# A change to a kernel

A Trainium2 kernel in raw Bass. Each change is traced through the code before it is run; then its result is given, and at the end why.

## The inputs

From the reference program:

~~~python
D_MODEL = 1024
BATCH = 1
SEQ = 512
DEPTH = 2
N_A_LAYERS = DEPTH // 2
N_B_LAYERS = DEPTH - N_A_LAYERS
SSM_GROUP = 16
SSM_GROUPS = D_MODEL // SSM_GROUP
SSM_STATE = 64
SSM_CHUNK = 128
DT_MIN = 1e-3
DT_MAX = 1e-1
HEAD_DIM = 64
N_HEADS = D_MODEL // HEAD_DIM
N_KV_HEADS = N_HEADS // 4
GQA_GROUP = N_HEADS // N_KV_HEADS
WINDOW = 128
ATTN_BLOCK = 128
ROPE_THETA = 500000.0
ROT_DIM = HEAD_DIM // 4
D_FF = 4 * D_MODEL
PLE_DIM = 256
RMS_EPS = 1e-6
NEG_INF = -1e30
RET_HEADS = 8
RET_DK = 64
RET_DV = 128
RET_CHUNK = 128
CONV_W = 1024
CONV_K = 3
MLA_HEADS = 8
MLA_NOPE = 128
MLA_ROPE = 64
MLA_DV = 128
Q_LORA = 384
KV_LORA = 256
ROPE_BASE = 10000.0
EPS = 1e-6
N_EVEN = (DEPTH + 1) // 2
N_ODD = DEPTH // 2
RET_QK = RET_HEADS * RET_DK
RET_V = RET_HEADS * RET_DV
EVEN_SPLITS = (RET_QK, RET_QK, RET_V, RET_V, CONV_W, CONV_W, CONV_W, CONV_W)
EVEN_IN = sum(EVEN_SPLITS)
EVEN_MIX = RET_V + CONV_W
MLA_QK = MLA_NOPE + MLA_ROPE
MLA_V = MLA_HEADS * MLA_DV
def setup_inputs(seed=0):
    out = dict(first_inputs(seed))
    for name, value in second_inputs(seed + 1).items():
        if name != "x":
            out[name + "_2"] = value
    return out
def setup_inputs(seed=0):
    import zlib
    import numpy as np
    out = dict(_drawn_inputs(seed))
    spreads = {}
    factors = {'norm_mix': 3.442,
     'ssm_lambda_re': 8.0,
     'kv_norm': 5.161,
     'attn_sinks': 3.323,
     'norm_ple': 8.0,
     'post_norm_2': 2.852,
     'even_conv_b_2': 8.0,
     'ret_gn_2': 5.016,
     'q_a_norm_2': 8.0,
     'kv_a_norm_2': 4.708}
    for name, (base, spread) in spreads.items():
        noise = np.random.default_rng([zlib.crc32(name.encode()), seed]).standard_normal(out[name].shape)
        drawn = base * np.exp(spread * noise) if base else spread * noise
        out[name] = __import__('jax').numpy.asarray(drawn.astype(out[name].dtype))
    for name, factor in factors.items():
        out[name] = (out[name] * factor).astype(out[name].dtype)
    return out
~~~

## The kernel

This version passes the check below. Parts that the changes do not touch are left out, as marked.

~~~python
from contextlib import ExitStack
import numpy as np
import concourse.bass as bass
from concourse import mybir
F32 = mybir.dt.float32
FR = mybir.dt.float32r
I32 = mybir.dt.int32
ALU = mybir.AluOpType
ACT = mybir.ActivationFunctionType
AX_X = mybir.AxisListType.X
P = 128
TOK = 512
D = 1024
KT = D // P
# ... lines 15 to 18 left out
NEG = -1e30
GR, GH, NST = 64, 16, 64
ST = P // GH
# ... lines 22 to 27 left out
HD, NKV, GQA, WIN = 64, 4, 4, 128
NB = TOK // P
RH, RDK = 8, 64
MH, MN, MR = 8, 128, 64
QL, KL = 384, 256
RING = 4
# ... lines 34 to 46 left out
S0, SEG0, OUT0, NSTR, SEGS = {}, {}, {}, {}, {}
# ... lines 48 to 80 left out
class Chain:
    def __init__(self, eng, sem):
        self.eng, self.sem, self.n, self.at = eng, sem, 0, None
    def now(self):
        return self.n if self.at is None else self.n + self.at[0] * self.at[1]
    def link(self, ins):
        ins.then_inc(self.sem, 1)
        self.n += 1
        self.eng.wait_ge(self.sem, self.now())
    def each(self, i, per):
        self.at, self.first = (i, per), self.n
    def done(self, count):
        assert self.n - self.first == self.at[1], (self.n - self.first, self.at[1])
        self.n, self.at = self.first + self.at[1] * count, None
def program(nc, a):
    with ExitStack() as top:
        def sem(name):
            return top.enter_context(nc.semaphore(name))
        def area(stack, name, shape, dt=F32):
            return stack.enter_context(nc.sbuf_tensor(name, shape, dt))
        ps = top.enter_context(nc.psum_tensor("ps", [P, 8, 512], F32))
        NRM, SX, SY, SZ = 4, 5, 6, 7
# ... lines 103 to 106 left out
        with ExitStack() as s5:
# ... lines 108 to 121 left out
            T = area(s5, "T", [P, 2, ST * GH, GR // 2])
# ... lines 123 to 146 left out
        ev = area(main, "ev", [P, 2, TOK])
        sg = area(main, "sg", [P, TOK])
        sq = area(main, "sq", [P, TOK])
        acc = area(main, "acc", [P, TOK])
        std = area(main, "std", [P, TOK])
        rstd = area(main, "rstd", [P, TOK])
        cols = area(main, "cols", [P, 64])
# ... lines 154 to 156 left out
        with ExitStack() as st:
# ... lines 158 to 177 left out
            with ExitStack() as st2:
                ybuf = area(st2, "ybuf", [P, KT, TOK])
        with ExitStack() as st2:
            for k in ("C",):
# ... lines 182 to 185 left out
        with ExitStack() as st:
            qn = area(st, "qn", [P, MH, TOK])
            kn = area(st, "kn", [P, MH, TOK])
# ... lines 189 to 191 left out
            v3 = area(st, "v3", [P, NB, D])
# ... lines 193 to 198 left out
        ybuf3 = sg3
# ... lines 200 to 202 left out
        seg_done = sem("seg_done")
        evac = sem("evac")
        x_hi = sem("x_hi")
        x_lo = sem("x_lo")
        to_act = sem("to_act")
        to_dve = sem("to_dve")
        ssq_ready = sem("ssq_ready")
        sq_used = sem("sq_used")
        sq_made = sem("sq_made")
# ... lines 212 to 217 stand in the diff
        vt_ps = sem("vt_ps")
        vt_done = sem("vt_done")
        silu_done = sem("silu_done")
        dve_ch, act_ch = sem("dve_ch"), sem("act_ch")
        in_cst, in_lam, in_bc, in_x, in_d = sem("in_cst"), sem("in_lam"), sem("in_bc"), sem("in_x"), sem("in_d")
        in_h, in_p, in_pos, in_k = sem("in_h"), sem("in_p"), sem("in_pos"), sem("in_k")
# ... lines 224 to 237 left out
        def C(name):
            return cst[:, CC[name]]
        def gain(name, m):
            return gp[:, GC[name].start + m:GC[name].start + m + 1]
        eps = C("eps")
# ... lines 243 to 245 left out
        U3 = MH * NB
        MSCALE = float(MN + MR) ** -0.5
# ... lines 248 to 250 left out
        def over(x, axis, n):
# ... lines 252 to 254 left out
            return x.to_broadcast(shape)
        def by_group(x):
            return x.rearrange("p (g h) -> p g h", h=GH)
        def matrices(eng, ch, out, tr, pw, pi, first, x, z, gs, op):
            def pws(p):
                return over(p[:, first:first + ST, gs].rearrange("p r g -> p g r"), 3, GH)
# ... lines 261 to 277 left out
        features = ps[:, SY:SZ + 1, :].rearrange("p b (t s c) -> p s c (b t)", t=ST // 2, s=2)
        def by_token(x):
            return x.rearrange("p (c t) -> p c t", t=ST)
        def stats(un, k):
            return cols[:, 8 * (un % SLOTS1) + 2 * k:8 * (un % SLOTS1) + 2 * k + 2]
        def pair_stats(pair, k):
            s0 = 2 * pair % SLOTS1
# ... lines 285 to 290 stand in the diff
        @block.sync
        def _(sp):
            sp.dma_start(lam[:, :, :], a["lam"]).then_inc(in_lam, 16)
            sp.dma_start(cst[:, :], a["cst"]).then_inc(in_cst, 16)
            sp.dma_start(gp[:, :], a["gp"]).then_inc(in_cst, 16)
            sp.dma_start(gch[:, :], a["gch"]).then_inc(in_d, 16)
            sp.dma_start(blk[:, :], a["blk"]).then_inc(in_d, 16)
# ... lines 298 to 304 left out
            def change_over(dst, src, done):
                for b in range(2):
                    sp.dma_start(dst[64 * b:64 * b + 64, :], src[64 - 64 * b:128 - 64 * b, :]).then_inc(done, 16)
# ... lines 308 to 329 left out
            sp.wait_ge(seg_done, SEG0["glu"])
# ... lines 331 to 341 left out
        def _(pool):
            def clear(first, last):
                for lag in range(first, last):
                    done = nc.gpsimd.memset(T[:, lag // ST, GH * (lag % ST):GH * (lag % ST + 1), :], 0.0)
# ... lines 346 to 360 left out
                nc.gpsimd.tensor_tensor(X["P"][1][:, k, :], p_raw[:, k, :], X["P"][0][:, k, :].bitcast(F32), ALU.subtract).then_inc(x_lo, 1)
# ... lines 362 to 368 left out
        def _(act):
            ch = Chain(act, act_ch)
            got = [0]
            nrm = [0]
            xs = [0]
            def split_strip(t, seg, slot=None, turn=None):
# ... lines 375 to 377 left out
                if not isinstance(seg, int) or seg > 0:
                    act.wait_ge(seg_done, seg)
# ... lines 380 to 387 left out
            def answer(ins):
                ins.then_inc(to_dve, 1)
# ... lines 390 to 392 left out
            def high(dst, m, src, scale=None):
                if scale is None:
                    nc.scalar.activation(X[dst][0][:, m, :], src, ACT.Copy).then_inc(x_hi, 1)
                else:
                    nc.scalar.activation(X[dst][0][:, m, :], src, ACT.Copy, scale=scale).then_inc(x_hi, 1)
                xs[0] += 1
            def root(n, bias=eps):
                nrm[0] += 1
                act.wait_ge(nrm_ps, nrm[0])
                nc.scalar.activation(std[:, :], ps[:, NRM, :], ACT.Sqrt, bias=bias, scale=1.0 / n).then_inc(nrm_std, 1)
# ... lines 403 to 409 left out
            nc.scalar.activation(tab[:, 8, :], tab[:, 7, :], ACT.Sin, bias=C("halfpi"), scale=-1.0).then_inc(tabs, 1)
            act.wait_ge(in_x, 16)
            nc.scalar.activation(S[:, :, :], u[:, :, :], ACT.Square).then_inc(sq_x, 1)
# ... lines 413 to 418 left out
            def rotations(q):
# ... lines 420 to 423 left out
                nc.scalar.activation(Wc[:, gs, :], Wc[:, gs, :], ACT.Sin, bias=C("halfpi"), scale=-2 * PI_IN).then_inc(w_ready, 1)
# ... lines 425 to 427 left out
            nc.scalar.activation(ssum[:, 1, :], ssum[:, 0, :], ACT.Sqrt, bias=eps, scale=1.0 / D).then_inc(std_x, 1)
# ... lines 429 to 491 left out
            for m in range(KT):
# ... lines 493 to 495 left out
                act.wait_ge(seg_done, SEG0["glu"] + 2 * m + 1)
# ... lines 497 to 500 left out
            def mlp(layer):
                root(D)
                for kind, c in (("up", 0), ("up", 1), ("down", 0), ("up", 2), ("down", 1), ("up", 3), ("down", 2), ("down", 3)):
                    name = f"{kind}{layer}_{c}"
                    if kind == "up":
                        dst = X[HIDDEN[layer][c % 2]][0]
                        with act.Fori(0, 8 // RING) as i:
                            for j in range(RING):
                                ahead_loop(name, i, j)
                                act.wait_ge(evac, OUT0[name] + RING * i + j + 1)
                                nc.scalar.activation(sg[:, :], ev[:, 0, :], ACT.Square)
                                nc.scalar.activation(dst[:, RING * i + j, :], ev[:, 0, :], ACT.Square).then_inc(x_hi, 1)
# ... lines 513 to 517 left out
                    else:
                        for m in range(KT):
                            ahead(name, m)
                            act.wait_ge(evac, OUT0[name] + m + 1)
                            high("B", m, h[:, m, :], gain(f"ple{layer}", m))
                            answer(nc.scalar.activation(sq[:, :], h[:, m, :], ACT.Square))
            def gate(layer):
                ahead(f"gate{layer}", 0)
                root(D)
                for m in range(KT):
# ... lines 528 to 531 left out
                    act.wait_ge(evac, OUT0[f"gate{layer}"] + m + 1)
# ... lines 533 to 540 left out
                if layer == 1:
                    act.wait_ge(seg_done, SEG0["even"])
                    for m in range(KT):
                        nc.scalar.activation(hsq[:, m, :], h[:, m, :], ACT.Square).then_inc(hsq_made, 1)
            mlp(0)
            gate(0)
            act.wait_ge(seg_done, SEG0["kv"])
# ... lines 548 to 557 left out
            for j in range(2):
                act.wait_ge(vt_ps, j + 1)
                nc.scalar.copy(v1[:, :, j * P:(j + 1) * P], ps[:, NRM, :].rearrange("p (n d) -> p n d", n=NB)).then_inc(vt_done, 1)
            act.dma_start(sq[:, :], a["p"][1, :, 0, :]).then_inc(in_p, 16)
            act.dma_start(acc[:, :], a["p"][1, :, 1, :]).then_inc(in_p, 16)
            def exp1(pair):
                asked()
                for un in (2 * pair, 2 * pair + 1):
                    for n in range(2):
                        last = nc.scalar.activation(sm1[:, un % SLOTS1, n, :], sm1[:, un % SLOTS1, n, :], ACT.Exp, bias=stats(un, NG)[:, n:n + 1],
                                                    scale=float(HD) ** -0.5, accum_out=stats(un, SUM)[:, n:n + 1])
# ... lines 569 to 595 left out
            for m in range(KT):
                ahead("wo", m)
                act.wait_ge(evac, OUT0["wo"] + m + 1)
# ... lines 599 to 608 left out
            act.wait_ge(nrm_ps, nrm[0])
            nc.scalar.activation(sq[:, :], ps[:, SX, :], ACT.Sqrt, bias=eps, scale=1.0 / D).then_inc(nrm_std, 1)
            for l in range(2, 8):
                ahead("even", l)
            def value(n, dst, m, bank=SZ):
                act.wait_ge(vt_ps, n + 1)
                nc.scalar.copy(dst[:, :, m * P:(m + 1) * P], ps[:, bank, :].rearrange("p (n d) -> p n d", n=NB)).then_inc(vt_done, 1)
# ... lines 616 to 620 left out
            for m in range(8):
                ahead("even", 16 + m)
                act.wait_ge(evac, E0 + 16 + m + 1)
                nc.scalar.activation(sgr[:, m, :], ev[:, m % 2, :], ACT.Silu).then_inc(silu_done, 1)
            def head_squares(hh):
                act.wait_ge(r_ps, hh + 1)
                nc.scalar.activation(sq[:, :], ps[:, (SZ, SY)[hh % 2], :], ACT.Square).then_inc(ssq_ready, 1)
            for t in range(8):
# ... lines 629 to 633 left out
                if t % 2:
                    root(P)
# ... lines 636 to 638 left out
                answer(nc.scalar.activation(cy[:, :], cu[:, 0:TOK], ACT.Identity, bias=gain("cb", t), scale=gain("cw", t)))
                if t % 2:
                    act.wait_ge(r_out, 2 * jp + 1)
                    root(P)
                ahead("even", 24 + 4 * t + 3)
                act.wait_ge(evac, E0 + 24 + 4 * t + 4)
                answer(nc.scalar.activation(sg[:, :], ev[:, 0, :], ACT.Silu))
                asked()
                high("A", t, cy[:, :])
            act.wait_ge(seg_done, SEG0["eout"])
# ... lines 649 to 662 stand in the diff
                asked()
                high("A", m, h[:, m, :], gain("pre1", m))
                if m >= 2:
                    act.wait_ge(sq_used, m - 1)
                nc.scalar.activation(squares[m % 2][:, :], h[:, m, :], ACT.Square).then_inc(sq_made, 1)
            root(D)
            O0 = OUT0["odd"]
            for m in range(5):
# ... lines 671 to 678 stand in the diff
            root(KL)
            for l in range(NSTR["kvb"]):
                ahead("kvb", l)
            for m in range(8):
                value(10 + m, v3, m, (SZ, NRM)[m % 2])
            def exp3(un):
                n, q0 = (un % NB + 1) * P, 8 * (un % SLOTS)
                asked()
                answer(nc.scalar.activation(sm3[:, un % SLOTS, 0:n], sm3[:, un % SLOTS, 0:n], ACT.Exp, bias=cols[:, q0 + 1:q0 + 2],
                                            scale=MSCALE, accum_out=cols[:, q0 + 2:q0 + 3]))
            def gates(m):
                act.wait_ge(evac, OUT0["mgate"] + m + 1)
# ... lines 691 to 693 left out
            for un in range(U3):
                n = (un % NB + 1) * P
# ... lines 696 to 698 left out
                nc.scalar.copy(ev[:, un % 2, 0:n], ps[:, 2 + un % 2, 0:n]).then_inc(pt_ready, 1)
                if un % NB == 0 and un:
                    gates(un // NB - 1)
                if un % NB == 1 and un > NB:
                    act.wait_ge(o_out, un // NB)
                    high("C", un // NB - 1, sg[:, :])
                if un % NB == 2:
                    ahead("mgate", un // NB)
# ... lines 707 to 713 stand in the diff
            nrm = [0]
            def product(slot, k, bank, xh, xl, first, last):
                w = slice(k * P, (k + 1) * P)
                out = ps[:, bank, :]
                nc.tensor.matmul(out, whi[:, slot, w], xh, start=first, stop=False)
                nc.tensor.matmul(out, whi[:, slot, w], xl, start=False, stop=False)
                return nc.tensor.matmul(out, wlo[:, slot, w], xh, start=False, stop=last)
            def short_strip(name, l, per, k_tiles, x, xt, x0=0, banks=None):
                slot = (S0[name] + l) % RING
                pe.wait_ge(lo_ready, S0[name] + l + 1)
                for q in range(per):
                    o = OUT0[name] + per * l + q
# ... lines 726 to 731 left out
                    last.then_inc(seg_done, 1)
            pe.wait_ge(in_d, 32)
            pe.wait_ge(in_cst, 32)
            def transpose_inputs(sl):
                pe.wait_ge(e_ready, sl + 1)
                for half in range(2):
                    if sl:
                        pe.wait_ge(et_sb, 2 * sl - 1 + half)
                    for g in range(4):
                        last = nc.tensor.transpose(ps[:, 2 + half, g * P:(g + 1) * P], E[:, sl % 2, 4 * half + g, :], C("ident"))
# ... lines 742 to 788 left out
                    last = nc.tensor.transpose(ps[:, SY + t // 4, t % 4 * P:(t % 4 + 1) * P], yt[:, pair % 2, t, :, :].rearrange("p g h -> p (g h)"), C("ident"))
# ... lines 790 to 800 left out
            def strip(name, l, j, x, xt, step=1, each=None):
                slot, bank = (S0[name] + j) % RING, (OUT0[name] + j) % RING
                pe.wait_ge(lo_ready, S0[name] + l + 1)
                pe.wait_ge(evac, OUT0[name] + l - RING + 1)
# ... lines 805 to 810 left out
                last.then_inc(seg_done, 1)
            def first_strips(name, n, x, xt, step=1, each=None):
                pe.wait_ge(lo_ready, S0[name] + n)
                pe.wait_ge(evac, OUT0[name] + n - RING)
                for k in range(KT):
                    pe.wait_ge(x_lo, xt + step * k + 1)
                    for l in range(n):
                        last = product((S0[name] + l) % RING, k, (OUT0[name] + l) % RING, X[x][0][:, k, :], X[x][1][:, k, :], k == 0, k == KT - 1)
                        if k == KT - 1:
                            last.then_inc(seg_done, 1)
                    if each is not None:
                        each(k)
            def strip_part(name, l, part, x, bank=NRM, ahead=0):
                slot = (S0[name] + l) % RING
                if part == 0:
                    pe.wait_ge(lo_ready, S0[name] + l + 1)
                    pe.wait_ge(evac, OUT0[name] + l - ahead)
                for k in (2 * part, 2 * part + 1):
                    last = product(slot, k, bank, X[x][0][:, k, :], X[x][1][:, k, :], k == 0, k == KT - 1)
                if part == 3:
                    last.then_inc(seg_done, 1)
            def add_squares(k):
                pe.wait_ge(sq_made, k + 1)
                last = nc.tensor.matmul(ps[:, NRM, :], C("ones"), squares[k % 2][:, :], start=(k == 0), stop=(k == KT - 1))
                last.then_inc(sq_used if k < KT - 1 else nrm_ps, 1)
# ... lines 836 to 845 left out
            def norm(src=None, bank=NRM):
                nrm[0] += 1
                pe.wait_ge(ssq_ready, nrm[0])
                nc.tensor.matmul(ps[:, bank, :], C("ones"), acc[:, :] if src is None else src, start=True, stop=True).then_inc(nrm_ps, 1)
            def mlp(layer):
                for kind, c in (("up", 0), ("up", 1), ("down", 0), ("up", 2), ("down", 1), ("up", 3), ("down", 2), ("down", 3)):
                    if kind == "up":
                        strips(f"up{layer}_{c}", MLP_IN[layer], XT[f"mlp{layer}"], between=None if c else norm)
# ... lines 854 to 859 stand in the diff
                for k in range(n):
                    last = nc.tensor.transpose(ps[:, bank, k * P:(k + 1) * P], src[:, k * P:(k + 1) * P], C("ident"))
                return last
            short_strip("proj0", 1, 4, 2, "P", XT["p0"])
            strips("glu", "B", XT["y"], n=16)
            mlp(0)
            first_strips("kv", 3, "A", XT["kvq"])
            norm()
            strip("kv", 3, 3, "A", XT["kvq"])
            strip("q", 0, 0, "C", XT["kvq"] + 8)
            pe.wait_ge(evac, OUT0["q"] + 1)
            partners(0, "perm1", kv1[:, 0, :], SX)
            partners(1, "perm1", kv1[:, 1, :], SY)
# ... lines 873 to 876 left out
            partners(2, "perm1", q1[:, 0, :], SZ)
            pe.wait_ge(vt_done, 2)
            def query_half(m, half, part):
                if 2 * half + part == 0 and m >= 2:
                    pe.wait_ge(rope_done, 3 + m - 2)
                strip_part("q", m, 2 * half + part, "C", QB[m % 2], 1)
            def query_partners(m):
                pe.wait_ge(evac, OUT0["q"] + m + 1)
# ... lines 885 to 915 left out
            def out_part(l, k):
# ... lines 917 to 923 left out
                if k == KT - 1:
                    last.then_inc(seg_done, 1)
# ... lines 926 to 953 left out
                        last = nc.tensor.transpose(ps[:, 2 + un % 2, k * P:(k + 1) * P], sm1[:, un % SLOTS1, k // 2, k % 2 * P:(k % 2 + 1) * P], C("ident"))
# ... lines 955 to 977 left out
            nc.tensor.matmul(ps[:, SX, :], C("ones"), acc[:, :], start=True, stop=True).then_inc(nrm_ps, 1)
            for l in range(3, 8):
                even(l)
            for m in range(8):
# ... lines 982 to 985 left out
                if m:
                    pe.wait_ge(evac, OUT0["even"] + 8 + m)
                    if m > 1:
                        pe.wait_ge(vt_done, 2 + m - 1)
                    transposes(ev[:, (m - 1) % 2, :], SZ).then_inc(vt_ps, 1)
            pe.wait_ge(evac, OUT0["even"] + 16)
            pe.wait_ge(vt_done, 2 + 7)
            transposes(ev[:, 1, :], SZ).then_inc(vt_ps, 1)
# ... lines 994 to 1017 left out
            def ret_out(jp, b):
# ... lines 1019 to 1021 left out
                for n in range(NB):
                    cc = slice(n * P, (n + 1) * P)
                    nc.tensor.matmul(ps[:, (SZ, SY)[b], cc], v2[:, n, hh * P:(hh + 1) * P], ev[:, 1, cc], start=(n == 0), stop=False)
                for n in range(1, NB):
                    cc = slice(n * P, (n + 1) * P)
                    last = nc.tensor.matmul(ps[:, (SZ, SY)[b], cc], acc[r, cc], q2[r, jp, cc], start=False, stop=(n == NB - 1))
                last.then_inc(r_ps, 1)
            for l in range(32):
# ... lines 1030 to 1037 left out
                elif l % 8 == 4:
                    norm(sq[:, :])
                    ret_out(jp, 1)
                elif l % 8 == 5:
                    norm(sq[:, :])
            with pe.Fori(0, 2) as i:
                for j in range(8):
                    slot, bank = (S0["eout"] + j) % RING, (OUT0["eout"] + j // 2) % RING
                    pe.wait_ge(lo_ready, S0["eout"] + j + 1 + 8 * i)
                    if j % 2 == 0:
                        pe.wait_ge(evac, OUT0["eout"] + j // 2 - RING + 1 + 4 * i)
                    x, xt = ("A", XT["conv"]) if j % 2 == 0 else ("C", XT["ret"])
                    for k in range(KT):
                        if j < 2:
# ... lines 1052 to 1058 stand in the diff
                if l == 2:
                    pe.wait_ge(evac, OUT0["odd"] + 1)
                    partners(18, "perm2", kr, SX)
            norm()
            for l in range(NSTR["qb"]):
                short_strip("qb", l, 2, 3, "L", XT["lat"])
            norm()
            for l in range(NSTR["kvb"]):
                short_strip("kvb", l, 4, 2, "L", XT["lat"], 3)
                pe.wait_ge(evac, OUT0["kvb"])
# ... lines 1069 to 1071 left out
            for m in range(8):
                pe.wait_ge(evac, OUT0["kvb"] + 8 + m + 1)
# ... lines 1074 to 1077 left out
                transposes(sm3[:, m % SLOTS, :], (SZ, NRM)[m % 2]).then_inc(vt_ps, 1)
            pe.wait_ge(evac, OUT0["mgate"])
            def scores3(un):
                hh, n = un // NB, un % NB
# ... lines 1082 to 1085 left out
                nc.tensor.matmul(ps[:, un % 2, 0:keys], qn[:, hh, qs], kn[:, hh, 0:keys], start=True, stop=False)
                nc.tensor.matmul(ps[:, un % 2, 0:keys], qr[:, hh // 2, qs], krz[:, hh % 2, 0:keys], start=False, stop=True).then_inc(sc_ps, 1)
            def values3(un):
                hh, n = un // NB, un % NB
# ... lines 1090 to 1092 left out
                for kb in range(n + 1):
                    last = nc.tensor.matmul(ps[:, SX + hh % 2, n * P:(n + 1) * P], v3[:, kb, hh * P:(hh + 1) * P], ev[:, un % 2, kb * P:(kb + 1) * P],
                                            start=(kb == 0), stop=(kb == n))
                if n == NB - 1:
# ... lines 1097 to 1100 left out
            for un in range(U3):
                strip_part("mgate", un // 4, un % 4, "A")
                if un + 3 < U3:
                    scores3(un + 3)
                pe.wait_ge(p_ready, U1 + un + 1)
                if un >= 2:
                    pe.wait_ge(pt_ready, U1 + un - 1)
                transposes(sm3[:, un % SLOTS, :], 2 + un % 2, un % NB + 1).then_inc(pt_ps, 1)
                if un:
# ... lines 1110 to 1121 stand in the diff
            dt, lr, th, y, r, mag, sn, cs, ar, ai, den, inv, nr, cr, ci, t1, t2, m8, tn = (
                t(k) for k in (0, 1, 2, 3, 4, 5, 6, 8, 9, 10, 11, 12, 13, 14, 15, 18, 19, M8, 21))
            lre, lim = lam[:, 0, :], lam[:, 1, :]
            dve.wait_ge(in_lam, 16)
            dve.wait_ge(tabs, 1)
            V.tensor_tensor(lr, lre, dt, ALU.mult)
            ch.link(V.tensor_tensor(th, lim, dt, ALU.mult))
            def reduce_angle(x, k):
                ch.link(V.tensor_scalar(k, x, 1.0 / TWO_PI, ROUND, ALU.mult, ALU.add))
                ch.link(V.tensor_scalar(k, k, ROUND, None, ALU.subtract))
                for part in (PI_A, PI_B, PI_C):
                    ch.link(V.scalar_tensor_tensor(x, k, -part, x, ALU.mult, ALU.add))
# ... lines 1134 to 1141 left out
            V.tensor_tensor(den, t1, t2, ALU.add)
            ch.link(V.tensor_scalar(nr, ar, 1.0, None, ALU.subtract))
            V.reciprocal(inv, den)
            V.tensor_tensor(t1, nr, lre, ALU.mult)
            ch.link(V.tensor_tensor(t2, ai, lim, ALU.mult))
            ch.link(V.tensor_tensor(cr, t1, t2, ALU.add))
# ... lines 1148 to 1187 left out
            def scan(sl):
# ... lines 1189 to 1196 left out
                V.tensor_tensor_scan(z2[:, :], dec[:, :, :].rearrange("p g c -> p (g c)"), z1[:, :], 0.0, ALU.mult, ALU.add).then_inc(z_ready, 1)
# ... lines 1198 to 1205 left out
            def inputs(sl):
# ... lines 1207 to 1212 left out
                matrices(V, ch, E[:, sl % 2, :, :].rearrange("p g n -> p (g n)"), bt[:, :], pEr, sEi, 0, b1, b2, gs, ALU.add).then_inc(e_ready, 1)
# ... lines 1214 to 1227 left out
            V.tensor_reduce(ssum[:, 0, :], ps[:, NRM, :].rearrange("p (g c) -> p c g", c=NC), AX_X, ALU.add).then_inc(ss_x, 1)
# ... lines 1229 to 1232 left out
            V.tensor_scalar(bC[:, 0, :], bC[:, 0, :], C("sgn"), None, ALU.mult).then_inc(c_ready, 1)
# ... lines 1234 to 1240 left out
            for sl in range(NSL):
                if sl in (NSL // 2, NSL - 1):
                    b = int(sl == NSL - 1)
                    dve.wait_ge(k_out, b + 1)
                    V.tensor_tensor(kst[0:GH, b, :, :], kst[0:GH, b, :, :], skip[:, b, :, :], ALU.add).then_inc(kst_ready, 1)
# ... lines 1246 to 1257 left out
            def answered():
                given[0] += 1
                dve.wait_ge(to_dve, given[0])
            def out_ready(name, o, ends=1):
                dve.wait_ge(seg_done, SEG0[name] + ends * (o + 1))
# ... lines 1263 to 1273 left out
            def start_sum():
                V.memset(acc[:, :], 0.0).then_inc(acc_add, 1)
                adds[0] += 1
            def add_square(last):
                dve.wait_ge(acc_add, adds[0])
                V.tensor_tensor(acc[:, :], acc[:, :], sq[:, :], ALU.add).then_inc(ssq_ready if last else acc_add, 1)
                adds[0] += not last
            def root(dst=rstd):
                nrm[0] += 1
                dve.wait_ge(nrm_std, nrm[0])
                ch.link(V.reciprocal(dst[:, :], std[:, :]))
            def scaled(name, o, dst, ends=1, at=None, by=None):
                out_ready(name, o, ends)
                V.tensor_tensor(dst, bank(name, o) if at is None else ps[:, at, :], (rstd if by is None else by)[:, :], ALU.mult).then_inc(evac, 1)
            def rotate(n, src, dst, part_bank, cos, sin, s1, s2):
# ... lines 1289 to 1291 left out
                V.tensor_tensor(dst, s1, s2, ALU.add).then_inc(rope_done, 1)
# ... lines 1293 to 1320 left out
            for m in range(KT + 1):
# ... lines 1322 to 1327 left out
                if m < KT:
                    answered()
                    out_ready("glu", 2 * m + 1)
                    V.tensor_tensor(ev[:, 0, :], bank("glu", 2 * m + 1), sg[:, :], ALU.mult).then_inc(evac, 2)
                if m < KT:
                    dve.wait_ge(evac, OUT0["glu"] + 2 * m + 2)
                    ask(V.tensor_tensor(h[:, m, :], h[:, m, :], ev[:, 0, :], ALU.add))
                    dve.wait_ge(to_act, asks[0])
            def mlp(layer):
                root()
                for kind, c in (("up", 0), ("up", 1), ("down", 0), ("up", 2), ("down", 1), ("up", 3), ("down", 2), ("down", 3)):
                    name = f"{kind}{layer}_{c}"
                    if kind == "up":
                        x = X[HIDDEN[layer][c % 2]]
                        with dve.Fori(0, 8 // RING) as i:
                            for j in range(RING):
                                o = RING * i + j
                                dve.wait_ge(seg_done, SEG0[name] + o + 1)
                                V.scalar_tensor_tensor(ev[:, 0, :], bank(name, j), 0.0, rstd[:, :], ALU.max, ALU.mult).then_inc(evac, 1)
                                dve.wait_ge(x_hi, xs[0] + o + 1)
                                V.tensor_tensor(x[1][:, o, :], sg[:, :], x[0][:, o, :].bitcast(F32), ALU.subtract).then_inc(x_lo, 1)
                        xs[0] += 8
                    elif c < CHUNKS - 1:
                        with dve.Fori(0, 8 // RING) as i:
                            for j in range(RING):
                                o = RING * i + j
                                dve.wait_ge(seg_done, SEG0[name] + o + 1)
                                V.tensor_tensor(h[:, o, :], bank(name, j), h[:, o, :], ALU.add).then_inc(evac, 1)
                    else:
                        dve.wait_ge(evac, OUT0[name])
                        start_sum()
                        for m in range(KT):
                            out_ready(name, m)
                            V.tensor_tensor(h[:, m, :], bank(name, m), h[:, m, :], ALU.add).then_inc(evac, 1)
                            dve.wait_ge(evac, OUT0[name] + m + 1)
# ... lines 1363 to 1365 left out
            def gate(layer):
# ... lines 1367 to 1383 left out
                for m in range(KT + 1):
# ... lines 1385 to 1388 left out
                    if m < KT:
# ... lines 1390 to 1392 left out
                        dve.wait_ge(to_act, asks[0])
# ... lines 1394 to 1398 left out
            dve.wait_ge(seg_done, SEG0["kv"])
# ... lines 1400 to 1403 left out
            dve.wait_ge(evac, OUT0["q"] + 1)
# ... lines 1405 to 1411 left out
            def masked_max(pair):
# ... lines 1413 to 1416 left out
                V.tensor_tensor(sm1[:, s0:s0 + 2, :, 0:256], ps[:, 0:2, :].rearrange("p b (n k) -> p b n k", n=2), over(msk, 1, 2), ALU.add).then_inc(sc_out, 1)
# ... lines 1418 to 1420 left out
            def reciprocals(pair):
                answered()
                un = 2 * pair + 1
                V.reciprocal(pair_stats(pair, RC), pair_stats(pair, SUM)).then_inc(rc_ready, 1)
# ... lines 1425 to 1431 left out
            dve.wait_ge(evac, OUT0["q"] + 2)
            rotate_q(1)
            masked_max(1)
            for pair in range(PAIRS):
# ... lines 1436 to 1439 left out
                if pair % 2 == 1 and m < KT:
                    dve.wait_ge(rope_done, 2 + m)
                    dve.wait_ge(evac, OUT0["q"] + m + 1)
# ... lines 1443 to 1455 left out
            for m in range(KT):
                out_ready("wo", m)
                V.tensor_tensor(h[:, m, :], bank("wo", m) if m >= 2 else ps[:, QB[m], :], h[:, m, :], ALU.add).then_inc(evac, 1)
                dve.wait_ge(evac, OUT0["wo"] + m + 1)
# ... lines 1460 to 1471 left out
            V.scalar_tensor_tensor(acc2, acc[:, :], EPS, acc2, ALU.mult, ALU.add).then_inc(ssq_ready, 2)
            root()
            nrm[0] += 1
            for o in range(8):
                scaled("even", o, (q2 if o < 4 else k2)[:, o % 4, :])
                if o == 3:
                    dve.wait_ge(nrm_std, nrm[0])
# ... lines 1479 to 1483 left out
            for m in range(8):
# ... lines 1485 to 1488 left out
                if m == 0:
                    dve.wait_ge(evac, OUT0["even"] + 8)
# ... lines 1491 to 1503 left out
            def masked_scores(jp, b):
# ... lines 1505 to 1507 left out
                V.tensor_tensor(by_chunk(ev[:, 1, :]), by_chunk(ps[:, (SZ, SY)[b], :]), over(rmask[:, hh, :], 1, NB), ALU.mult).then_inc(rs_sb, 1)
# ... lines 1509 to 1528 left out
            def head_out(jp, b):
                hh = 2 * jp + b
                nrm[0] += 1
                dve.wait_ge(nrm_std, nrm[0])
                ch.link(V.reciprocal(std[:, :], std[:, :]))
                ch.link(V.tensor_tensor(std[:, :], ps[:, (SZ, SY)[b], :], std[:, :], ALU.mult))
                V.scalar_tensor_tensor(sgr[:, hh, :], std[:, :], gain("gn", hh), sgr[:, hh, :], ALU.mult, ALU.mult).then_inc(r_out, 1)
            for k in range(8):
                o, jp = 24 + 4 * k, k // 2
                scaled("even", o, cu[:, 2:])
                scaled("even", o + 1, ev[:, 0, :])
                dve.wait_ge(evac, E0 + o + 2)
                ask(V.tensor_tensor(cu[:, 2:], cu[:, 2:], ev[:, 0, :], ALU.mult))
# ... lines 1542 to 1545 left out
                dve.wait_ge(to_act, asks[0])
                scaled("even", o + 2, ev[:, 0, :])
                answered()
                ch.link(V.scalar_tensor_tensor(cy[:, :], cu[:, 1:TOK + 1], gain("cw", 8 + k), cy[:, :], ALU.mult, ALU.add))
                ch.link(V.scalar_tensor_tensor(cy[:, :], cu[:, 2:TOK + 2], gain("cw", 16 + k), cy[:, :], ALU.mult, ALU.add))
                ch.link(V.tensor_tensor(cy[:, :], cy[:, :], ev[:, 0, :], ALU.mult))
# ... lines 1552 to 1555 left out
                scaled("even", o + 3, ev[:, 0, :])
                answered()
                ask(V.tensor_tensor(cy[:, :], cy[:, :], sg[:, :], ALU.mult))
                dve.wait_ge(to_act, asks[0])
                low("A", k, cy[:, :])
                if k % 2 == 0:
                    masked_scores(jp, 1)
            dve.wait_ge(r_out, RH)
            for hh in range(RH):
# ... lines 1565 to 1583 stand in the diff
                        else:
                            last.then_inc(fin, 1)
                    if m and name == "eout":
                        dve.wait_ge(to_act, asks[0] - (m < KT))
                        low("A", m - 1, h[:, m - 1, :], gain("pre1", m - 1))
            post("eout", ybuf, "post0", 2)
            root()
            scaled("odd", 0, kr)
# ... lines 1592 to 1599 stand in the diff
                    dve.wait_ge(rope_ps, 19)
                    ch.link(V.tensor_tensor(ev[:, 1, :], ps[:, SX, :], rsin[:, :], ALU.mult))
                    for b in range(2):
                        r, z = slice(64 * b, 64 * b + 64), slice(64 - 64 * b, 128 - 64 * b)
# ... lines 1604 to 1614 stand in the diff
            dve.wait_ge(x_lo, xs[0])
            for l in range(NSTR["kvb"]):
                for q in range(4):
                    o = 4 * l + q
                    if o < 8:
                        scaled("kvb", o, kn[:, o, :], by=sq)
                    else:
                        if o >= 8 + SLOTS:
                            dve.wait_ge(vt_ps, 10 + o - 8 - SLOTS + 1)
                        scaled("kvb", o, sm3[:, o % SLOTS, :], by=sq)
                rotate(19 + l, qr[:, l, :], qr[:, l, :], ps[:, SX + l % 2, :], rcos[:, :], rsin[:, :], ev[:, 0, :], ev[:, 1, :])
                dve.wait_ge(rope_done, 20 + l)
            dve.wait_ge(evac, OUT0["mgate"])
            dve.wait_ge(vt_ps, 18)
            dve.wait_ge(in_cm, 16)
            def masked_max3(un):
                n, q0 = (un % NB + 1) * P, 8 * (un % SLOTS)
                dve.wait_ge(sc_ps, PAIRS + un + 1)
                V.tensor_tensor(sm3[:, un % SLOTS, 0:n], ps[:, un % 2, 0:n], cm[:, TOK - n:TOK], ALU.add).then_inc(sc_out, 1)
                dve.wait_ge(sc_out, PAIRS + un + 1)
                ch.link(V.tensor_reduce(cols[:, q0:q0 + 1], sm3[:, un % SLOTS, 0:n], AX_X, ALU.max))
                ask(V.tensor_scalar(cols[:, q0 + 1:q0 + 2], cols[:, q0:q0 + 1], -MSCALE, None, ALU.mult))
            def normed3(un):
                n, q0 = (un % NB + 1) * P, 8 * (un % SLOTS)
                answered()
                ch.link(V.reciprocal(cols[:, q0 + 3:q0 + 4], cols[:, q0 + 2:q0 + 3]))
                V.tensor_scalar(sm3[:, un % SLOTS, 0:n], sm3[:, un % SLOTS, 0:n], cols[:, q0 + 3:q0 + 4], None, ALU.mult).then_inc(p_ready, 1)
            def gated(hh):
                dve.wait_ge(o_ps, KT + hh + 1)
                dve.wait_ge(silu_done, 8 + hh + 1)
                V.tensor_tensor(sg[:, :], ps[:, SX + hh % 2, :], sg3[:, hh, :], ALU.mult).then_inc(o_out, 1)
# ... lines 1646 to 1665 left out
def constants():
# ... lines 1667 to 1702 left out
    gen, first = np.where(band, 0.0, NEG), np.where(band & (kj >= P), 0.0, NEG)
# ... lines 1704 to 1714 left out
def layouts(v):
# ... lines 1716 to 1743 left out
    def cols(x):
# ... lines 1745 to 1778 left out
~~~

## The check

Each version is built for the chip and then run in the instruction-level simulator with its race detector on. The run must end, and the outputs must be finite and agree with the reference within bounds. A version can fail by a data race, a semaphore race, a deadlock, NaN or inf, wrong values, a read of memory that it has not written, or a refusal by the build. The simulator fills memory that was never written with NaN and refuses most reads of bytes that still belong to an earlier tile.

## Change 1, to the kernel above

~~~diff
--- before.py
+++ after.py
@@ -212,6 +212,7 @@
         hsq_made = sem("hsq_made")
         nrm_ps = sem("nrm_ps")
         nrm_std = sem("nrm_std")
+        last_sq, tok_rc, nrm_bc = sem("last_sq"), sem("tok_rc"), sem("nrm_bc")
         acc_add = sem("acc_add")
         rope_ps = sem("rope_ps")
         rope_done = sem("rope_done")
@@ -285,6 +286,7 @@
             return cols[:, 8 * s0:8 * (s0 + 2)].rearrange("p (s k) -> p s k", s=2)[:, :, 2 * k:2 * k + 2]
         MX, NG, SUM, RC = range(4)
         finpre, eps2 = cols[:, 0:KT], cols[:, KT:KT + 1]
+        tok_std, tok_rstd = cols[:, 48:48 + NB], cols[:, 48 + NB:48 + 2 * NB]
         acc2 = cu[:, 2:]
         hsq = v2[:, :, :].rearrange("p n (a t) -> p (n a) t", a=2)
         block = top.enter_context(nc.Block())
@@ -649,14 +651,20 @@
             for hh in range(RH):
                 act.wait_ge(r_out, hh + 1)
                 high("C", hh, sgr[:, hh, :])
-            def post(name):
+            def post(name, ends):
                 for m in range(KT):
                     for l in ((2 * m, 2 * m + 1) if name == "eout" else (m,)):
                         ahead(name, l)
-                    act.wait_ge(evac, OUT0[name] + m + 1)
-                    answer(nc.scalar.activation(sq[:, :], (ybuf if name == "eout" else ybuf3)[:, m, :], ACT.Square))
-                root(D)
-            post("eout")
+                    if m < KT - 1:
+                        act.wait_ge(evac, OUT0[name] + m + 1)
+                        answer(nc.scalar.activation(sq[:, :], (ybuf if name == "eout" else ybuf3)[:, m, :], ACT.Square))
+                nrm[0] += 1
+                act.wait_ge(seg_done, SEG0[name] + ends * KT)
+                act.wait_ge(ssq_ready, nrm[0] - (name == "oout"))
+                nc.scalar.activation(sq[:, :], ps[:, (OUT0[name] + KT - 1) % RING, :], ACT.Square).then_inc(last_sq, 1)
+                act.wait_ge(nrm_ps, nrm[0])
+                nc.scalar.activation(tok_std, ps[:, SZ, 0:NB], ACT.Sqrt, bias=eps, scale=1.0 / D).then_inc(nrm_std, 1)
+            post("eout", 2)
             act.dma_start(cm[:, :], a["cm"]).then_inc(in_cm, 16)
             ahead("odd", 0)
             for m in range(KT):
@@ -671,8 +679,8 @@
                 ahead("odd", 1 + m)
                 act.wait_ge(evac, O0 + 1 + m + 1)
                 high("L", m, kn[:, m, :], gain("qa", m) if m < 3 else gain("kva", m - 3))
-                answer(nc.scalar.activation(sq[:, :], kn[:, m, :], ACT.Square))
-                if m == 2:
+                answer(nc.scalar.activation(ev[:, 0, :] if m == 4 else sq[:, :], kn[:, m, :], ACT.Square))
+                if m == 3:
                     root(QL)
             for l in range(NSTR["qb"]):
                 ahead("qb", l)
@@ -707,7 +715,7 @@
             gates(MH - 1)
             act.wait_ge(o_out, MH)
             high("C", MH - 1, sg[:, :])
-            post("oout")
+            post("oout", 1)
             assert xs[0] == XT["oo"] + 8
         @block.tensor
         def _(pe):
@@ -854,6 +862,20 @@
                     else:
                         strips(f"down{layer}_{c}", HIDDEN[layer][c % 2], XT[f"hid{layer}_{c}"])
                 strips(f"gate{layer}", "B", XT[f"gate{layer}"], between=norm)
+            def token_norm(i):
+                def token_sums(x, first, last):
+                    for j in range(NB):
+                        done = nc.tensor.matmul(ps[:, SZ, j:j + 1], x[:, j * P:(j + 1) * P], C("ones")[:, 0:1], start=first and j == 0, stop=last and j == NB - 1)
+                    return done
+                nrm[0] += 1
+                pe.wait_ge(ssq_ready, nrm[0])
+                token_sums(acc, True, False)
+                pe.wait_ge(last_sq, i + 1)
+                token_sums(sq, False, True).then_inc(nrm_ps, 1)
+                pe.wait_ge(tok_rc, i + 1)
+                for j in range(NB):
+                    last = nc.tensor.matmul(ps[:, SY, j * P:(j + 1) * P], tok_rstd[:, j:j + 1].to_broadcast([P, P]), C("ident"), start=True, stop=True)
+                last.then_inc(nrm_bc, 1)
             def partners(n, perm, src, bank):
                 nc.tensor.matmul(ps[:, bank, :], C(perm), src, start=True, stop=True).then_inc(rope_ps, 1)
             def transposes(src, bank, n=NB):
@@ -1052,7 +1074,7 @@
                             pe.wait_ge(x_lo, xt + k + 1)
                         last = product(slot, k, bank, X[x][0][:, k, :], X[x][1][:, k, :], j % 2 == 0 and k == 0, j % 2 == 1 and k == KT - 1)
                     last.then_inc(seg_done, 1)
-            norm()
+            token_norm(0)
             first_strips("odd", 2, "A", XT["odd"], each=add_squares)
             for l in range(2, NSTR["odd"]):
                 strip("odd", l, l, "A", XT["odd"])
@@ -1110,12 +1132,12 @@
                     values3(un - 1)
             values3(U3 - 1)
             strips("oout", "C", XT["oo"])
-            norm()
+            token_norm(1)
         @block.vector
         def _(dve):
             ch = Chain(dve, dve_ch)
             V = nc.vector
-            asks, given, nrm = [0], [0], [0]
+            asks, given, nrm, norms = [0], [0], [0], [0]
             xs = [XT["y"]]
             def t(k):
                 return tab[:, k, :]
@@ -1565,19 +1587,28 @@
                 low("C", hh, sgr[:, hh, :])
             def post(name, buf, g, ends):
                 start_sum()
+                norms[0] += 1
                 for m in range(KT):
-                    out_ready(name, m, ends)
+                    if m < KT - 1:
+                        out_ready(name, m, ends)
+                    else:
+                        dve.wait_ge(last_sq, norms[0])
                     V.tensor_copy(buf[:, m, :], bank(name, m)).then_inc(evac, 1)
-                    answered()
-                    add_square(m == KT - 1)
-                root()
+                    if m < KT - 1:
+                        answered()
+                        add_square(m == KT - 2)
+                nrm[0] += 1
+                dve.wait_ge(nrm_std, nrm[0])
+                V.reciprocal(tok_rstd, tok_std).then_inc(tok_rc, 1)
+                dve.wait_ge(nrm_bc, norms[0])
+                dve.wait_ge(evac, OUT0[name] + KT)
                 for m in range(KT + 1):
                     if m < KT:
                         if m >= 2 and name == "eout":
                             dve.wait_ge(to_act, asks[0] - 1)
                         elif m >= 2:
                             dve.wait_ge(fin, m - 1)
-                        ch.link(V.scalar_tensor_tensor(ev[:, m % 2, :], buf[:, m, :], gain(g, m), rstd[:, :], ALU.mult, ALU.mult))
+                        ch.link(V.scalar_tensor_tensor(ev[:, m % 2, :], buf[:, m, :], gain(g, m), ps[:, SY, :], ALU.mult, ALU.mult))
                         last = V.tensor_tensor(h[:, m, :], h[:, m, :], ev[:, m % 2, :], ALU.add)
                         if name == "eout":
                             ask(last)
@@ -1592,8 +1623,11 @@
             start_sum()
             for m in range(5):
                 scaled("odd", 1 + m, kn[:, m, :])
+                if m == 4:
+                    root(sg)
                 answered()
-                add_square(m in (2, 4))
+                if m < 3:
+                    add_square(m == 2)
                 low("L", m, kn[:, m, :], gain("qa", m) if m < 3 else gain("kva", m - 3))
                 if m == 1:
                     V.tensor_tensor(ev[:, 0, :], kr[:, :], rcos[:, :], ALU.mult)
@@ -1604,11 +1638,8 @@
                         V.memset(krz[z, b, :], 0.0)
                         last = V.tensor_tensor(krz[r, b, :], ev[r, 0, :], ev[r, 1, :], ALU.add)
                     last.then_inc(rope_done, 1)
-                if m == 2:
-                    dve.wait_ge(nrm_ps, nrm[0] + 1)
-                    start_sum()
+            V.tensor_tensor(acc[:, :], sq[:, :], ev[:, 0, :], ALU.add).then_inc(ssq_ready, 1)
             dve.wait_ge(rope_done, 19)
-            root(sg)
             for o in range(12):
                 scaled("qb", o, qn[:, o, :] if o < 8 else qr[:, o - 8, :], by=sg)
             root(sq)
~~~

### Trace

1. The hunks in order.
 - New semaphores `last_sq, tok_rc, nrm_bc`.
 - New views `tok_std = cols[:, 48:52]` and `tok_rstd = cols[:, 52:56]`.
 - ACT `post`: seven squares by the old path. The eighth is read from PSUM into `sq`, then a Sqrt of `ps[:, SZ, 0:4]` goes to `tok_std`.
 - ACT odd loop: the m=4 square goes to `ev[:, 0, :]`, and `root(QL)` moves from m=2 to m=3.
 - The call becomes `post("oout", 1)`.
 - PE: `token_norm` writes SZ columns 0..3 and then all of SY. It replaces `norm()` after eout and after oout.
 - DVE: `norms`, a changed `post` that reads `ps[:, SY, :]`, `root(sg)` moved into m=4, and a single add of `sq` and `ev` that replaces the second running sum.

2. Does `token_sums` give the right numbers? `acc[:, j*P:(j+1)*P]` is a [128 features, 128 tokens] stationary operand and the moving operand is one column of ones. Column j of SZ therefore gets, on partition t, the sum for token 128j+t. Only j=0 of the first call has `start`. By the Trainium skill's PSUM page it clears the bits of the whole bank and not the data, so j=1, 2, 3 find clear bits and overwrite. The second call, over `sq`, finds set bits and adds. No later `start` falls within the group. `acc` holds tiles 0..6 and `sq` tile 7, so the sum covers all 1024 features, scaled by 1/D.

3. Does the broadcast come out by token? The stationary operand is `tok_rstd[:, j:j+1].to_broadcast([P, P])` with value r[k] in every column, and the moving operand is the identity. out[m, n] = sum over k of r[k]·I[k, n] = r[n] for every m. Four writes with `start=True` go to disjoint columns, and each finishes alone, so clearing bits loses no data. The result is rstd along the free axis, the shape `rstd` had. The operands are SBUF F32 and the output is PSUM, which is legal for TensorE.

4. Eighth strip in `post`. ACT waits `SEG0[name] + ends * KT`: 16 for eout, where each of the 2×8 trips increments `seg_done`, and 8 for oout. The bank is (OUT0+7)%4. In eout the last trip has j=7, so j//2=3, and (OUT0+3)%4 is the same bank. Can DVE's copy of that bank run beside ACT's read? DVE waits `last_sq` for norms 1 and then 2, the increment on that very activation. The two readers are serialized.

5. Is `sq` overwritten while DVE still adds square 6? ACT waits `ssq_ready`, which `add_square(m == KT - 2)` raises on the add that reads `sq`. The count needs care. ACT's `nrm` counts `nrm_ps` increments, while PE's counts `ssq_ready`. `add_squares` raises `nrm_ps` once with no `ssq_ready`. It is used only with `odd`, after eout and before oout; its absolute counts `sq_made k+1` fit a single use. Hence eout needs no correction and oout needs minus one, which is what `(name == "oout")` does. The even norms add 2 through `then_inc(ssq_ready, 2)`, with the matmul into SX one of the `nrm_ps` pair. The other lies in lines left out, so equality up to eout rests on those.

6. Cycle check in `post`. ACT answers m=0..6 and DVE consumes seven. DVE's seventh add raises `ssq_ready`. PE runs the `acc` sums, ACT's `last_sq` releases the `sq` sums, and `nrm_ps` releases ACT's Sqrt. `nrm_std` releases DVE's reciprocal, `tok_rc` releases PE and `nrm_bc` releases DVE. Each wait has an earlier producer. The eighth copy needs only `last_sq`. The removed `root()` had been the gap before `buf` was read, and `dve.wait_ge(evac, OUT0[name] + KT)` now covers all eight copies.

7. Are SZ and SY free? Before eout both hold retention outputs, and DVE passes `dve.wait_ge(r_out, RH)` before `post`. ACT's head squares precede those heads. Before oout, SX and SY hold `values3` results; `gated` reads them before DVE reaches `post`. SZ was last read by ACT's `value` copies, and the ACT squares answered in `post` come after. During DVE's SY loop PE goes on to `odd`, with banks 0..3, NRM and SX. The next SY use is partners l=1 in kvb, gated by later DVE evacuations.

8. `cols` 48..55. `finpre` and `eps2` are columns 0..8. The softmax slots are 8 columns each and finish before each `post`. On the second pass ACT writes `tok_std` only after DVE has gone through `gated` and the adds. PE's first read of `tok_rstd` ends before `nrm_bc`, which DVE awaits before anything else could rewrite it.

9. Odd loop, m=2: DVE's third add raises `ssq_ready`. At m=3 ACT waits `evac` O0+5, which DVE issues after that add. VectorE is a strict FIFO per the Trainium skill's TensorE page, so `sq` is free. ACT answers and then enters `root(QL)`. PE's `norm()` comes after strip 5 of odd. Could ACT block PE there? The passing code blocked ACT one trip sooner, at m=2, with fewer `ahead` calls made, so the new place demands no more.

10. m=4: DVE evacuates and raises `evac` O0+6, then `root(sg)` waits `nrm_std`, supplied by ACT's root at m=3. ACT then squares into `ev[:, 0, :]`. Is that area busy? DVE used it at m=1 for the rotation, and m=4's evacuation follows those reads in DVE order. Nothing else touches it before the final add.

11. Final add: `acc + sq + ev` splits as acc = sq(m=3) + ev(m=4), with five answers given and taken. PE's first read of `acc` is over, because `root(sg)` followed `nrm_ps` and `nrm_std`. `ssq_ready` still rises twice in this section, so the oout count stands. `root(KL)` may overwrite `std` only after the second `nrm_ps`, by which time DVE has read `std` for `sg`. `root(sq)` writes `sq` after the add has read it, with many scaled strips between.

12. Operand check. `scalar_tensor_tensor` takes `buf` from SBUF and `ps[:, SY, :]` from PSUM, one PSUM tensor, which the Trainium skill's PSUM page allows. The gain is an SBUF pointer. Later reads of `rstd` come after the pre1 `root()`, which rewrites it, so its missing write in `post` leaves nothing stale.

13. Weighing. The riskiest new access is ACT's write of the eighth square into `sq`, closed by `act.wait_ge(ssq_ready, nrm[0] - (name == "oout"))` if the unseen counts agree, with PE's read closed by `last_sq`. No fault was met in the printed lines. The forecast is a pass, with some doubt left for the omitted counts.

Verdict before the run: it passes the check (chance of passing: 84 in 100).

### Result

The version passed the check. It also gave the right result on a Trainium2 chip.

## Why change 1 passed

A near version failed with a data race:

~~~text
PsumBankConflict: PSUM bank conflict (core 0): Activation READ(ps) and the earlier DVE READ(ps) both use PSUM bank 3, partitions 0-31, and nothing orders them: the earlier instruction is DVE instruction #997 and engine Activation is only synchronized with DVE instructions through #996.
Prior Instruction I-13157 : DVE TensorCopy wait:S[seg_done]>=268 out=[dt.float32@ybuf_set+3584:[[4096, 128], [1, 512]]] in=[dt.float32@ps_set+1536:[[4096, 128], [1, 512]]]  update:S[evac]++1
[cut]
~~~

From that version to this one:

~~~diff
--- before.py
+++ after.py
@@ -661,5 +661,5 @@
                 nrm[0] += 1
                 act.wait_ge(seg_done, SEG0[name] + ends * KT)
-                act.wait_ge(ssq_ready, nrm[0])
+                act.wait_ge(ssq_ready, nrm[0] - (name == "oout"))
                 nc.scalar.activation(sq[:, :], ps[:, (OUT0[name] + KT - 1) % RING, :], ACT.Square).then_inc(last_sq, 1)
                 act.wait_ge(nrm_ps, nrm[0])
@@ -680,5 +680,5 @@
                 act.wait_ge(evac, O0 + 1 + m + 1)
                 high("L", m, kn[:, m, :], gain("qa", m) if m < 3 else gain("kva", m - 3))
-                answer(nc.scalar.activation((rstd if m == 4 else sq)[:, :], kn[:, m, :], ACT.Square))
+                answer(nc.scalar.activation(ev[:, 0, :] if m == 4 else sq[:, :], kn[:, m, :], ACT.Square))
                 if m == 3:
                     root(QL)
@@ -1588,6 +1588,10 @@
             def post(name, buf, g, ends):
                 start_sum()
+                norms[0] += 1
                 for m in range(KT):
-                    out_ready(name, m, ends)
+                    if m < KT - 1:
+                        out_ready(name, m, ends)
+                    else:
+                        dve.wait_ge(last_sq, norms[0])
                     V.tensor_copy(buf[:, m, :], bank(name, m)).then_inc(evac, 1)
                     if m < KT - 1:
@@ -1596,5 +1600,4 @@
                 nrm[0] += 1
                 dve.wait_ge(nrm_std, nrm[0])
-                norms[0] += 1
                 V.reciprocal(tok_rstd, tok_std).then_inc(tok_rc, 1)
                 dve.wait_ge(nrm_bc, norms[0])
@@ -1636,5 +1639,5 @@
                         last = V.tensor_tensor(krz[r, b, :], ev[r, 0, :], ev[r, 1, :], ALU.add)
                     last.then_inc(rope_done, 1)
-            V.tensor_tensor(acc[:, :], sq[:, :], rstd[:, :], ALU.add).then_inc(ssq_ready, 1)
+            V.tensor_tensor(acc[:, :], sq[:, :], ev[:, 0, :], ALU.add).then_inc(ssq_ready, 1)
             dve.wait_ge(rope_done, 19)
             for o in range(12):
~~~

The place most likely to break is the last strip in `post`. Its PSUM bank now has two readers: ACT's `nc.scalar.activation(sq[:, :], ps[:, (OUT0[name] + KT - 1) % RING, :], ACT.Square)` and DVE's `V.tensor_copy(buf[:, m, :], bank(name, m))`. The PSUM skill page states the rule: two engines on one bank and quadrant at once collide, reads against reads included.

In this version DVE's eighth copy is preceded by `dve.wait_ge(last_sq, norms[0])`, and `last_sq` is raised by that very activation, so ACT's read ends first.

In the near version the eighth copy waited only on `out_ready`. ACT waited on `seg_done` and on `ssq_ready`, which follows DVE's add of the seventh square, an instruction earlier than the eighth copy. The message shows this: the TensorCopy waits on `seg_done` only, and ACT is synchronized with DVE "only ... through #996" while the copy is #997. Raising `norms[0]` before the loop makes the awaited value 1, then 2.

The near version also differs in the `ssq_ready` count and in `rstd` against `ev[:, 0, :]` as scratch. Its message shows neither.

The trace in hindsight. The forecast was right. Step 4 decided it, naming the bank and closing it with `last_sq`, the increment "on that very activation". Steps 5, 10 and 11 closed the other two differing places.

Step 7 has a part that the print leaves open: "The next SY use is partners l=1 in kvb". The qb strips come earlier and pass no `banks`, so their banks lie in lines left out; the claim cannot be read from the print, though nothing printed contradicts it: DVE takes those strips through `bank(name, o)`, as it does the other ring strips.

Step 5's equality up to eout and parts of step 7 rested on left-out lines; the clean run settles both for the checker, and the chip run gave the right result.

To carry over. When a change makes a second engine read a PSUM bank and quadrant that another engine also reads, check that a wait before the later read covers the earlier one, for example on a semaphore raised by that read itself, since read against read collides too.
